# A change to a kernel

A Trainium2 kernel in raw Bass. Each change is traced through the code before it is run; then its result is given, and at the end why.

## The inputs

From the reference program:

~~~python
D_MODEL = 1024
BATCH = 1
SEQ = 256
DEPTH = 2
HEAD_DIM = 64
N_HEADS = D_MODEL // HEAD_DIM
N_HEADS_A = N_HEADS // 4
N_HEADS_B = N_HEADS // 4
N_HEADS_C = N_HEADS - N_HEADS_A - N_HEADS_B
WIDTH_A = N_HEADS_A * HEAD_DIM
WIDTH_B = N_HEADS_B * HEAD_DIM
WIDTH_C = N_HEADS_C * HEAD_DIM
DIFF_DIM = HEAD_DIM // 2
ROPE_THETA = 500000.0
ROPE_FRACTION = 4
Q_BLOCK = 128
MOBA_BLOCK = 256
MOBA_TOPK = 3
MOBA_Q_CHUNK = 32
DILATED_PATTERNS = ((128, 1), (512, 4), (2048, 16))
SW_BLOCK = 128
D_FF = ((8 * D_MODEL // 3 + 255) // 256) * 256
CONV_WIDTH = 3
EPS = 1e-6
NEG_INF = -1e30
DEPTH_2 = 1
SSM_WIDTH = D_MODEL // 2
SSM_GROUP = 16
SSM_GROUPS = SSM_WIDTH // SSM_GROUP
SSM_STATE = 64
DT_MIN = 1e-3
DT_MAX = 1e-1
ATTN_HEADS = 8
ATTN_KV_HEADS = 2
ATTN_WIDTH = ATTN_HEADS * HEAD_DIM
IDX_HEADS = 8
IDX_DIM = 32
TOPK_MAX = 256
ROPE_THETA_2 = 10000.0
NEG_BIG = -1e30
PEER_HEADS = 8
PEER_KEYS = 128
PEER_EXPERTS = PEER_KEYS * PEER_KEYS
PEER_KEY_DIM = 128
PEER_TOPK = 16
def setup_inputs(seed=0):
    out = dict(first_inputs(seed))
    for name, value in second_inputs(seed + 1).items():
        if name != "x":
            out[name + "_2"] = value
    return out
def setup_inputs(seed=0):
    import zlib
    import numpy as np
    out = dict(_drawn_inputs(seed))
    spreads = {}
    factors = {'a_re_2': 200.0,
     'norm_f_g_2': 22.961,
     'a_im_2': 32.4,
     'log_dt_2': 34.992,
     'b_re_2': 35.432,
     'b_im_2': 35.992,
     'c_re_2': 38.952,
     'c_im_2': 38.976}
    for name, (base, spread) in spreads.items():
        noise = np.random.default_rng([zlib.crc32(name.encode()), seed]).standard_normal(out[name].shape)
        drawn = base * np.exp(spread * noise) if base else spread * noise
        out[name] = __import__('jax').numpy.asarray(drawn.astype(out[name].dtype))
    for name, factor in factors.items():
        out[name] = (out[name] * factor).astype(out[name].dtype)
    return out
~~~

## The kernel

This version passes the check below. Parts that the changes do not touch are left out, as marked.

~~~python
import math
from contextlib import ExitStack
import numpy as np
import concourse.bass as bass
from concourse import mybir
F32 = mybir.dt.float32
F32R = mybir.dt.float32r
I32 = mybir.dt.int32
U32 = mybir.dt.uint32
BF16 = mybir.dt.bfloat16
ALU = mybir.AluOpType
ACTF = mybir.ActivationFunctionType
# ... lines 13 to 38 left out
    def up(self, *events):
        self.n += self.step
        for ev in events:
            self.values[ev] = self.n
        return self.sem
class Engine:
    def __init__(self, e, counting):
        self.e, self.counting, self.met = e, counting, {}
    def wait_ge(self, signal, *events):
        if not events:
            value = signal.n
        elif self.counting:
            value = 0
        else:
            value = max(signal.values[ev] for ev in events)
        if value > self.met.get(signal.name, 0):
            self.met[signal.name] = value
            self.e.wait_ge(signal.sem, value)
class Count:
    def then_inc(self, sem, n):
        return self
# ... lines 60 to 62 left out
    tensor_tensor = tensor_scalar = scalar_tensor_tensor = tensor_copy = tensor_reduce = op
    tensor_tensor_scan = tensor_tensor_reduce = copy_predicated = reciprocal = op
    max = max_index = match_replace = op
# ... lines 66 to 72 stand in the diff
            return where.enter_context(nc.sbuf_tensor(name, [128, n], dt))
        gcol_s = scoped(ctx, "gcol", 96)
        xs = scoped(ctx, "xs", 2048)
        ids = scoped(ctx, "ids", 128)
# ... lines 77 to 92 left out
        mix = scoped(sc_l, "mix", 2048)[:, :].rearrange("p (t d) -> p t d", t=2)
        att = scoped(sc_l, "att", 3072)[:, :]
        headtmp = scoped(sc_l, "headtmp", 512)[:, :]
# ... lines 96 to 121 left out
        banks = [ctx.enter_context(nc.psum_tensor(f"bank{i}", [128, 512], F32)) for i in range(8)]
        def signal(name, step=1):
            return Signal(ctx.enter_context(nc.semaphore(name)), name, step)
# ... lines 125 to 133 stand in the diff
            first[name] = len(plan)
            plan.extend(units)
        def quarters(w, split=True):
            return [(w[:, h * 1024:h * 1024 + 1024], 1024, split) for h in range(w.shape[1] // 1024)]
        WOUT = [(0, 0), (0, 1), (1, 0), (1, 1), (0, 2), (1, 2), (0, 3), (1, 3)]
        for L in range(DEPTH):
# ... lines 140 to 146 stand in the diff
        stage(("row", "n", 2), [(rows_d[5], 1024, False)])
        FILL = ["qqqq", "uqq", "qqk", "ugg", "ggg", "ugg", "ggg", "gg"]
        kinds = "u" + "".join(FILL) + "gggg"
        left = {"u": [(wu_d[n], 1024, False) for n in range(4)], "q": quarters(wqkv_d[0], False) + quarters(wqkv_d[1], False),
                "k": [(wqk_d, 320, False)], "g": sum([quarters(wga_d[n], False) for n in range(4)], [])}
        of_kind = {a: [len(plan) + i for i, b in enumerate(kinds) if b == a] for a in left}
        stage("wu", [left[a].pop(0) for a in kinds])
# ... lines 154 to 166 left out
        held, halves_of, before, halved = [], [], {}, {}
# ... lines 168 to 240 left out
        def sml(c, n):
            return sml_s[:, c:c + n]
# ... lines 243 to 248 stand in the diff
        maskC = con(K_MC, 512).rearrange("p (t k) -> p t k", t=2)
        maskD = con(K_MD, 512).rearrange("p (t k) -> p t k", t=2)
        pos_i = stat(2).bitcast(I32)
        neghalf = stat(8)
        ss, ms, rstd, rstg, sqg = stat(4), stat(2), stat(2), stat(2), stat(2)
# ... lines 254 to 256 left out
        ang, ra, rb, rn = stat(24), stat(24), stat(24), stat(24)
# ... lines 258 to 269 left out
        m8 = stat(8)
        convs = [sml(S_CONV + 176 * L, 176).rearrange("p (n j) -> p n j", j=4) for L in range(DEPTH)]
# ... lines 272 to 277 stand in the diff
        view = [qkv[:, :, 768 * g:768 * g + 512].rearrange("p t (u d) -> p t u d", d=32 if g == DIFF else 64) for g in range(4)]
        out_bank = {DIFF: (4, 7), DIL0: (4, 4), DIL1: (7, 7), CAUSAL: (4, 4)}
# ... lines 280 to 363 left out
        def RT(n):
# ... lines 365 to 368 left out
        S = RT(4096).rearrange("p (t n c) -> p t n c", t=2, n=16)
# ... lines 370 to 373 left out
        pos = RT(128).bitcast(U32).rearrange("p (h k) -> p h k", h=8)
# ... lines 375 to 393 left out
        bank_of = {}
        def ps(*item):
            return banks[bank_of[item]][:, :]
# ... lines 397 to 400 left out
        def quad(bank, n=4):
# ... lines 402 to 409 left out
        def sp(q):
            q.e.dma_start(x[:, 1, :], x_d[:, 1, :]).then_inc(x1_in.up("x"), 16)
# ... lines 412 to 419 left out
            q.e.dma_start(out_d[tcols(0), :], xg[:, 0, :]).then_inc(out_sent.up("first"), 16)
            q.wait_ge(dve_out, ("fin", 1))
            q.e.dma_start(out_d[tcols(1), out_half[0]], xg[:, 1, out_half[0]]).then_inc(out_sent.up("second"), 16)
            q.wait_ge(out_sent, "first", "second", "last")
        def pe(p):
            emptied = [None] * 8
            turn = [0]
# ... lines 427 to 429 left out
            def claim(b):
                if emptied[b]:
                    p.wait_ge(emptied[b][0], *emptied[b][1:])
# ... lines 433 to 449 left out
            def turned(st, src, ncol, ts, after, of=range(8)):
                for t in ts:
                    for k0, n in parts(st, 0, ncol // 4):
                        b = rot(of)
                        claim(b)
                        p.wait_ge(*after(t, k0 // 4))
                        for k in range(n):
                            m = p.e.transpose(banks[b][:, k * 128:k * 128 + 128], src[:, t, (k0 + k) * 128:(k0 + k + 1) * 128], ids[:, :])
# ... lines 458 to 463 stand in the diff
                        b = rot()
                        claim(b)
                        p.wait_ge(dve_out, ("nrm", st, t))
                        for k in range(4):
                            m = p.e.transpose(banks[b][:, k * 128:k * 128 + 128], src[:, t, (4 * q + k) * 128:(4 * q + k + 1) * 128], ids[:, :])
                        m.then_inc(pe_out.up(("T", st, t, q)), 1)
                        bank_of["T", st, t, q] = b
# ... lines 471 to 522 left out
            def ready_tokens(st):
                return lambda t, k: p.wait_ge(dve_out, ("hT", st, t, part_of(st, k)))
            def whole_at(st, t, q):
                p.wait_ge(dve_out if q else act_out, ("hT", st, t, q))
            def ready_whole(st):
                return lambda t, k: whole_at(st, t, k // 4)
            def ready_whole_both(st):
# ... lines 530 to 535 stand in the diff
                    claim(score_bank(i))
                    ready(i)
                for i in pair:
# ... lines 539 to 541 left out
                    emptied[b] = (dve_out, ("msk", tag, i))
# ... lines 543 to 564 left out
            def kept_streaming(n, b):
                claim(b)
                for k in range(n):
                    p.e.transpose(banks[b][:, 128 * (k % 4):128 * (k % 4) + 128], ids[:, :], ids[:, :])
            p.wait_ge(id_in, "id")
            turned(("n", 0), mix, 8, (0, 1), lambda t, q: (dve_out, ("nrm", ("n", 0), t, q)))
            for L in range(DEPTH):
# ... lines 572 to 575 left out
                def v_ready(i):
                    n = (1, 2, 4, 5)[maps1[i][8]]
                    p.wait_ge(dve_out, ("ev", "win", L, n, 0))
                    p.wait_ge(act_out, ("ev", "win", L, n, 1))
                def qk_turned(js, of=(0, 1)):
                    for j in js:
                        b = rot(of)
                        claim(b)
                        p.wait_ge(pool_out if j // 4 else dve_out, ("rope", L, j // 4))
# ... lines 585 to 590 left out
                def out_turned(g, of):
                    b = rot(of)
                    claim(b)
                    p.wait_ge(dve_out, ("mix", L, g))
# ... lines 595 to 627 left out
                def out_unit(j, halves, between=()):
                    n, h = WOUT[j]
                    i = first["wout", L] + j
                    for t in halves:
                        if t == 0:
                            unit(i)
                        b = (5, 6, 7, 1)[2 * n + t]
                        if h == 0:
                            claim(b)
                        m = mm3(banks[b][:, :], [hT(("n",), 2 * h + k, tcols(t)) for k in range(2)], [unit_pair(i, k, 2, slice(0, 512)) for k in range(2)], h == 0, h == 3,
                                lambda k: p.wait_ge(dve_out, ("mT", L, h)))
                        if h == 3:
                            bank_of[("wout", L), n, t] = b
                            emptied[b] = (dve_out, ("xa", L, t, n))
                            m.then_inc(pe_out.up(("mm", ("wout", L), n, t), ("used", i) if t else None), 1)
                        elif t:
                            m.then_inc(pe_out.up(("used", i)), 1)
                        if t == 0:
                            for c in between:
                                att_steps_of(c)
# ... lines 648 to 658 left out
                for j in range(6):
# ... lines 660 to 669 left out
                            out_turned(g, (0, 1))
                    if j == 5:
# ... lines 672 to 692 stand in the diff
                acc = [[rot() for _ in range(2)] for _ in range(2)]
                for f, t in down_order:
                    i = first["wdown", L] + f
                    if t == 0:
                        unit(i)
                    for n in range(2):
# ... lines 699 to 701 left out
                        p.wait_ge(pool_out, ("y", L, f))
# ... lines 703 to 760 left out
            def state_out(m):
# ... lines 762 to 766 left out
                p.wait_ge(pool_out, ("prod", 2 * m + 1))
# ... lines 768 to 775 left out
            def queries_turned(j):
# ... lines 777 to 782 left out
                elif j == 6:
                    p.wait_ge(pool_out, "ropeI")
# ... lines 785 to 838 left out
            up = by_tokens("wsu", range(first["wsu"], n_units), 2, 512, 2, 2, 0, lambda t, k: p.wait_ge(dve_out, ("glu", k // 2)), lambda n, t: (dve_out, ("gs", n, t)), of=(6, 7), whole=gt2)
            def attention_up(t, n):
                b = 2 * t + n
                for h in range(2):
# ... lines 843 to 847 left out
                    p.wait_ge(act_out, ("hT", "ya", t))
# ... lines 849 to 858 left out
            def ya_turned(t):
# ... lines 860 to 864 left out
                m.then_inc(pe_out.up(("T", "ya", t)), 1)
# ... lines 866 to 972 left out
        def act(a):
            def load(out, src, sig, ev):
                a.e.dma_start(out, src).then_inc(sig.up(ev), 16)
            at = [0]
            def stream(i):
                stream_up_to(until[i])
            def stream_up_to(last):
                while at[0] <= last:
                    u = at[0]
                    at[0] += 1
                    if plan[u][2]:
# ... lines 984 to 986 left out
                        a.e.activation(high_of(u), raw_of(u), ACTF.Copy).then_inc(act_hi.up(("hi", u)), 1)
            def do(out, src, f, ev, **kw):
                a.e.activation(out, src, f, **kw).then_inc(act_out.up(ev), 1)
            def squares(st, t, src, spare, n, *after):
                a.wait_ge(*after)
# ... lines 992 to 994 left out
            def stream_to_norm(st, first_u, row, buf, ev):
                for h in range(4):
# ... lines 997 to 1000 left out
                    if h == 3:
                        half_squares(st, 1, buf, 1, dve_out, ev + (1, 1))
                        turned(st, (0,), 2)
                    stream(first_u + h)
                stream(row)
                turned(st, (1,), 2)
            def turned(st, ts, nq):
                for t in ts:
# ... lines 1009 to 1014 stand in the diff
                if held_by(maps, i) is not None:
                    a.wait_ge(pe_out, ("eT", tag, held_by(maps, i) // 2 * 2))
                do(buf[:, 1024 + 256 * (i % NB):1024 + 256 * (i % NB) + 128 * nk], buf[:, 256 * (i % NB):256 * (i % NB) + 128 * nk], ACTF.Exp, ("ex", tag, i),
                   bias=mx[:, i:i + 1], scale=-1.0, accum_out=den[:, den_of(maps, i):den_of(maps, i) + 1])
            def weights_copied(tag, maps, buf, c):
                if pair_of(maps, c) and c // 2 % 2:
                    a.wait_ge(pe_out, ("eT", tag, c))
# ... lines 1022 to 1027 stand in the diff
            stream_up_to(first["win", 0])
            load(con_s[:, 0:K_W - 128], consts_d[:, 128:K_W], con_in, "con")
            load(sml(0, S_W), smalls_d, sml_in, "sml")
            turned(("n", 0), (0, ), 2)
            stream_up_to(first["win", 0] + 1)
            turned(("n", 0), (1, ), 2)
            stream(0)
            for L in range(DEPTH):
# ... lines 1036 to 1052 left out
                for k in range(24):
                    if k == 0 and L:
                        turned(("n", 1), (1,), 2)
                    if k % 4 == 3:
                        a.wait_ge(pe_out, ("mm", ("win", L), k // 4, 1))
                        do(qkv[:, 1, k // 4 * 512:k // 4 * 512 + 512], ps(("win", L), k // 4, 1), ACTF.Copy, ("ev", "win", L, k // 4, 1))
                    qk_turned(QK_TURNS[L].get(k, ()))
                    stream(first["win", L] + k)
                    if k == 0 and L == 0:
                        a.wait_ge(dve_out, "ra")
                        do(sinP, ra, ACTF.Sin, "sinP")
                        a.wait_ge(dve_out, "rb")
# ... lines 1065 to 1070 left out
                    if k == STATES[0] - 1 and L == 0:
                        a.wait_ge(sml_in, "sml")
# ... lines 1073 to 1078 left out
                for j in range(6):
# ... lines 1080 to 1092 left out
                    if j == 5:
                        for g in OUT_TURNS[5]:
# ... lines 1095 to 1109 stand in the diff
                def y_high(f):
                    a.wait_ge(pool_out, ("ym", L, f))
                    do(yTh[:, f, :], cb[f % 4][0], ACTF.Copy, ("yh", L, f))
                if L == 0:
                    do(sn, t16[0], ACTF.Sin, "sn")
                    do(sh, t16[0], ACTF.Sin, "sh", scale=0.5)
                    do(cn, t16[2], ACTF.Sin, "cn")
                for f in range(NTILE):
                    stream(first["wup", L] + 2 * f)
                    stream(first["wup", L] + 2 * f + 1)
                    if f >= 4:
# ... lines 1121 to 1131 stand in the diff
                for f, t in down_order:
                    if f == NTILE - 1 and L:
                        squares("g", t, x[:, t, :], hn2[:, t, :], 0, dve_out, ("xd", L, t, 1))
                        a.wait_ge(act_out, ("sq", "g", t, 0))
                        squares("g", t, mix[:, t, :], hn2[:, t, :], 1, dve_out, ("xg", t))
# ... lines 1137 to 1146 left out
            a.wait_ge(pe_out, ("used", first["wdown", 1] + NTILE - 1))
            a.e.dma_start(ssb[:, 0:1024], wsm_d[:, 0:1024]).then_inc(wsb_in.up("wsb"), 16)
            a.e.dma_start(cw, wsm_d[:, 1024:2048]).then_inc(wsc_in.up("wsc"), 16)
            for t in range(2):
                a.wait_ge(pe_out, ("T", ("n", 2), t, 0))
                do(hTw[:, 0:4, tcols(t)], quad(ps("T", ("n", 2), t, 0)), ACTF.Copy, ("hT", ("n", 2), t, 0))
# ... lines 1153 to 1160 left out
            def queries():
                for n in range(2):
                    for h in range(4):
                        if h == 3:
                            for t in range(2):
                                a.wait_ge(pe_out, ("mm", "wqkv", n, t))
                                do(proj[:, t, n * 512:(n + 1) * 512], ps("wqkv", n, t), ACTF.Copy, ("ev", "wqkv", n, t))
                        yield
            def index_queries():
                for t in range(2):
                    a.wait_ge(pe_out, ("mm", "wqk", 0, t))
                    do(proj[:, t, 1024:1064], ps("wqk", 0, t)[:, 0:40], ACTF.Copy, ("ev", "wqk", 0, t))
# ... lines 1173 to 1186 left out
            def index_scores(i):
                t, h = idx_of[i]
                a.wait_ge(pe_out, ("idx", i))
                a.wait_ge(pool_out, ("prod", N_REL))
                do(rel[t][:, h:8:4, :], ps("idx", i)[:, 0:256 * t + 256].rearrange("p (s k) -> p s k", s=2), ACTF.Relu, ("rel", i))
            fill = {"q": queries(), "k": index_queries(), "g": gates_projected()}
            for m, f in [(m, f) for m in range(8) for f in range(len(FILL[m]))]:
                if (m, f) == (N_ROPE + 1, 1):
                    a.wait_ge(pool_out, "ropeI")
# ... lines 1196 to 1198 left out
                    a.wait_ge(pool_out, "ropeK")
# ... lines 1200 to 1214 left out
            def ya_turned(t):
                a.wait_ge(pe_out, ("T", "ya", t))
                do(hTw[:, 0:4, tcols(t)], quad(banks[4 + t]), ACTF.Copy, ("hT", "ya", t))
            for c in range(0, 20, 2):
# ... lines 1219 to 1224 left out
                if c == C_GLU:
                    for t in range(2):
                        a.wait_ge(act_out, ("ev", "wga", 3, t))
# ... lines 1228 to 1244 left out
            a.wait_ge(dve_out, ("nrm", ("f", 2), 1, 1))
            a.e.dma_start(spill_d, xs[:, :]).then_inc(spilled.up("spill"), 16)
# ... lines 1247 to 1254 left out
                    do(S[:, t, n:n + 4, :], quad(ps("S", t, n)), ACTF.Copy, ("S", t, n))
# ... lines 1256 to 1282 left out
            for j in range(128):
# ... lines 1284 to 1287 left out
                if j == 4:
                    a.wait_ge(spilled, "spill")
                    a.wait_ge(dve_out, ("G", N_GR - 1))
                    a.e.dma_start(xs[:, :], spill_d).then_inc(back_in.up("back"), 16)
# ... lines 1292 to 1299 left out
            a.wait_ge(pool_out, ("rs", "o", 1))
            do(xg[:, 1, out_half[1]], xg[:, 1, out_half[1]], ACTF.Identity, ("fin", 1), scale=rstd[:, 1:2])
            a.wait_ge(act_out, ("fin", 1))
            a.e.dma_start(out_d[tcols(1), out_half[1]], xg[:, 1, out_half[1]]).then_inc(out_sent.up("last"), 16)
        def dve(v):
            at = [0]
            def stream(i):
                stream_up_to(until[i])
            def stream_up_to(last):
                while at[0] <= last:
                    u = at[0]
                    at[0] += 1
                    if plan[u][2] and lower[u] == "d":
                        v.wait_ge(act_hi, ("hi", u))
                        v.e.tensor_tensor(low_of(u), raw_of(u), high_of(u).bitcast(F32), ALU.subtract).then_inc(dve_lo.up(("lo", u)), 1)
            def tt(out, a, b, op, ev=None, alone=False):
                if not alone:
                    v.wait_ge(dve_out)
                v.e.tensor_tensor(out, a, b, op).then_inc(dve_out.up(ev), 1)
# ... lines 1319 to 1327 left out
            def copy(out, a, ev=None, alone=False):
                if not alone:
                    v.wait_ge(dve_out)
                v.e.tensor_copy(out, a).then_inc(dve_out.up(ev), 1)
# ... lines 1332 to 1337 left out
            def mean(st, t, halves=True):
                v.wait_ge(act_out, ("sq", st, t, 1 if halves else 0))
                if halves:
# ... lines 1341 to 1357 stand in the diff
                        halves_low(st, k, n, tcols(t), quad(ps("T", st, t, k), n), ("hTh", st, t, k), ("hT", st, t, k))
            def reduced(out, src, tmp, quarter, ev):
                ts(tmp, src, 1.0 / TWO_PI, quarter, ALU.mult, ALU.add)
                ts(tmp, tmp, MAGIC, None, ALU.add, None)
                ts(tmp, tmp, MAGIC, None, ALU.subtract, None)
# ... lines 1363 to 1369 left out
            def opening():
                v.wait_ge(pos_in, "pos")
                v.wait_ge(con_in, "con")
# ... lines 1373 to 1378 left out
                v.wait_ge(sml_in, "sml")
# ... lines 1380 to 1465 left out
            def masked(tag, maps, buf, i):
                nk, mask, scale, b = maps[i][0], maps[i][4], maps[i][5], score_bank(i)
# ... lines 1468 to 1479 left out
            def to_norm(st, tag, first_u, row, buf, ev):
                def added(n, t):
                    v.wait_ge(pe_out, ("mm", tag, n, t))
                    add_to_x(n, t, ps(tag, n, t), ev + (t, n))
# ... lines 1484 to 1508 left out
            for L in range(DEPTH):
                spare = [mix[:, t, c:c + 128] for t in range(2) for c in (768, 896)]
                def difference(t):
# ... lines 1512 to 1528 left out
                    v.wait_ge(pool_out, ("rs", DIFF, L, t))
# ... lines 1530 to 1567 left out
                def added(t, n):
                    v.wait_ge(pe_out, ("mm", ("wout", L), n, t))
                    add_to_x(n, t, ps(("wout", L), n, t), ("xa", L, t, n))
                for k in range(24):
                    if k == 0 and L:
                        turned(("n", 1), (1,), 2)
                        v.wait_ge(pe_out, ("mm", ("win", L), 0, 0))
                        copy(qkv[:, 0, 0:512], ps(("win", L), 0, 0), ("ev", "win", L, 0, 0), alone=True)
                    elif k == 0 or k % 4 == 3 and k > 3:
                        v.wait_ge(pe_out, ("mm", ("win", L), k // 4, 0))
                        copy(qkv[:, 0, k // 4 * 512:k // 4 * 512 + 512], ps(("win", L), k // 4, 0), ("ev", "win", L, k // 4, 0), alone=True)
# ... lines 1579 to 1584 left out
                    if k == 3:
                        v.wait_ge(act_out, "cosP", ("ev", "win", L, 0, 1))
# ... lines 1587 to 1589 left out
                for j in range(6):
# ... lines 1591 to 1602 left out
                        att_step(c)
                    if j == 5:
# ... lines 1605 to 1627 stand in the diff
                        col, c = convs[L][:, f + NTILE * half, :], cb[f % 4][half]
                        bank = ps("up", L, f)[:, 256 * half:256 * half + 256]
                        v.wait_ge(act_out, ("c", L, f, half))
                        stt(c[:, 1:256], bank[:, 0:255], col[:, 1:2], c[:, 1:256], ALU.mult, ALU.add)
                        stt(c[:, 2:256], bank[:, 0:254], col[:, 0:1], c[:, 2:256], ALU.mult, ALU.add, ("conv", L, f, half))
                    if L == 0 and f >= 2:
                        next(constants_, None)
                tables = phase_tables(L)
                for f, t in down_order:
# ... lines 1637 to 1640 left out
                    if f == NTILE - 1:
# ... lines 1642 to 1644 left out
                        if L:
# ... lines 1646 to 1651 left out
                            v.wait_ge(pool_out, ("rs", "g", t))
# ... lines 1653 to 1655 left out
                            v.wait_ge(pool_out, ("rs", ("n", 2), t))
# ... lines 1657 to 1659 left out
                            v.e.scalar_tensor_tensor(hn2[:, t, :], mix[:, t, :], sqg[:, t:t + 1], raw_of(row2), ALU.mult, ALU.mult
                                                     ).then_inc(dve_out.up(("nrm", ("n", 2), t), ("used", row2) if t else None), 1)
# ... lines 1662 to 1670 left out
            for t in range(2):
                v.wait_ge(pe_out, ("T", ("n", 2), t, 1))
                copy(hTw[:, 4:8, tcols(t)], quad(ps("T", ("n", 2), t, 1)), ("hT", ("n", 2), t, 1), alone=True)
            krb = kr.unsqueeze(2).broadcast_to([128, 16, 32])
            kib = ki.unsqueeze(2).broadcast_to([128, 16, 32])
            v.wait_ge(wsb_in, "wsb")
# ... lines 1677 to 1682 left out
            v.wait_ge(wsc_in, "wsc")
# ... lines 1684 to 1724 left out
            def scanned(n):
                if n:
                    v.wait_ge(pool_out, ("prod", n - 1))
# ... lines 1728 to 1732 left out
            for n in range(16):
                products_summed(n)
                scanned(n)
                if n == 2 * N_ROPE + 1:
                    cosA = con(K_CA, 64).rearrange("p (t f) -> p t f", t=2)
                    sinA = con(K_SA, 64).rearrange("p (t f) -> p t f", t=2)
                    v.wait_ge(act_out, ("ev", "wqkv", 1, 1))
# ... lines 1740 to 1799 left out
                    copy(S[:, t, n:n + 4, :], quad(ps("S", t, n)), ("S", t, n), alone=True)
# ... lines 1801 to 1846 left out
            def sel_turned(t):
                bank = banks[2 + t]
                v.wait_ge(pe_out, ("sel", t))
                v.wait_ge(spilled, "spill")
# ... lines 1851 to 1903 left out
            v.wait_ge(back_in, "back")
            v.wait_ge(slot_in[slot[first["row", "o"]]], ("raw", first["row", "o"]))
            row = raw_of(first["row", "o"])
            for t in range(2):
                for n in range(2):
                    half = out_half[n]
# ... lines 1910 to 1915 left out
            v.wait_ge(pool_out, ("rs", "o", 0))
            ts(xg[:, 0, :], xg[:, 0, :], rstd[:, 0:1], None, ALU.mult, None, ("fin", 0))
            v.wait_ge(pool_out, ("rs", "o", 1))
            ts(xg[:, 1, out_half[0]], xg[:, 1, out_half[0]], rstd[:, 1:2], None, ALU.mult, None, ("fin", 1))
        def pool(g):
            at = [0]
            def stream(i):
                while at[0] <= until[i]:
                    u = at[0]
                    at[0] += 1
                    if plan[u][2] and lower[u] == "p":
                        g.wait_ge(act_hi, ("hi", u))
                        g.e.tensor_tensor(low_of(u), raw_of(u), high_of(u).bitcast(F32), ALU.subtract).then_inc(pool_lo.up(("lo", u)), 1)
            def tt(out, a, b, op, ev=None, alone=False):
                if not alone:
                    g.wait_ge(pool_out)
                g.e.tensor_tensor(out, a, b, op).then_inc(pool_out.up(ev), 1)
# ... lines 1933 to 1935 left out
            def stream_to_norm(st, first_u, row):
                root(st, 0)
                g.wait_ge(dve_out, ("nrm", st, 0, 1))
                stream(first_u)
                root(st, 1)
                g.wait_ge(dve_out, ("nrm", st, 1, 1))
# ... lines 1942 to 1958 left out
            g.e.memset(neghalf, -0.5).then_inc(pool_out.up("neghalf"), 1)
            for t in range(2):
                root(("n", 0), t)
            g.wait_ge(dve_out, ("nrm", ("n", 0), 1, 1))
            stream(0)
            for L in range(DEPTH):
# ... lines 1965 to 1968 left out
                for k in range(24):
                    if k < 23:
                        stream(first["win", L] + k)
                    if k in ROPES and ROPES[k] != DIFF:
                        g.wait_ge(dve_out, ("ev", "win", L, k // 4, 0), ("rope", L, DIFF))
                        g.wait_ge(act_out, "cosP", ("ev", "win", L, k // 4, 1))
                        rope(view[ROPES[k]], 8, cosp[:, :, 4:12], sinp[:, :, 4:12], spare, ("rope", L, ROPES[k]))
                    if k == 23:
                        stream(first["win", L] + k)
                    if k in (15, 19):
# ... lines 1979 to 1990 stand in the diff
                for f in range(NTILE):
                    stream(first["wup", L] + 2 * f)
                    stream(first["wup", L] + 2 * f + 1)
                    g.wait_ge(act_out, ("silu", L, f))
                    g.wait_ge(dve_out, ("conv", L, f, 1))
                    tt(cb[f % 4][0], cb[f % 4][2], cb[f % 4][1], ALU.mult, ("ym", L, f))
# ... lines 1997 to 1999 left out
                for f, t in down_order:
                    if f == NTILE - 1:
                        if L:
                            root("g", t)
                            root(("n", 2), t)
                            g.wait_ge(dve_out, ("nrm", ("n", 2), t))
                        else:
                            root(("n", 1), t)
                            g.wait_ge(dve_out, ("nrm", ("n", 1), t, 1))
# ... lines 2009 to 2012 left out
            for n in range(16):
# ... lines 2014 to 2020 left out
                if n == 2 * N_ROPE + 1:
                    cosI = con(K_CI, 32).rearrange("p (t f) -> p t f", t=2)
                    sinI = con(K_SI, 32).rearrange("p (t f) -> p t f", t=2)
                    g.wait_ge(act_out, ("ev", "wqk", 0, 1))
# ... lines 2025 to 2027 left out
                    g.wait_ge(act_out, ("ev", "wqkv", 1, 1))
# ... lines 2029 to 2050 left out
        for engine in (pe, sp, act, dve, pool):
# ... lines 2052 to 2083 left out
        for dim, kc, ks in ((64, K_CA, K_SA), (32, K_CI, K_SI)):
# ... lines 2085 to 2097 left out
def feat(v):
    return v.reshape(-1, 128).T
def layout(i):
# ... lines 2101 to 2106 left out
    for l in range(DEPTH):
        cv = np.stack([feat(np.asarray(i["conv_w"][l][j])) for j in range(3)] + [feat(np.asarray(i["conv_b"][l]))], axis=2)
        s[:, S_CONV + 176 * l:S_CONV + 176 * l + 176] = cv.reshape(128, 176)
        for j, n in enumerate(("lambda_q1", "lambda_k1", "lambda_q2", "lambda_k2")):
            s[:, S_LAM + 128 * l + 32 * j:S_LAM + 128 * l + 32 * j + 32] = np.asarray(i[n])[l]
        s[:, S_GD + 64 * l:S_GD + 64 * l + 64] = np.asarray(i["g_diff"])[l]
    s[:, S_DSK:S_DSK + 4] = feat(np.asarray(i["d_skip_2"])[0])
    s[:, S_LDT:S_LDT + 16] = np.repeat(np.asarray(i["log_dt_2"])[0].reshape(16, 2), 64, axis=1).T
# ... lines 2115 to 2120 stand in the diff
    rows = np.concatenate([np.arange(s, s + 256) for s in (0, 512, 768, 256)])
    a["win"] = np.stack([slabs(w_in[l][:, cols], 512) for l in range(DEPTH)])
    a["wout"] = np.stack([slabs(np.asarray(i["w_out"])[l][rows], 512) for l in range(DEPTH)])
    up = np.asarray(i["w_up"]).reshape(DEPTH, 8, 128, 2, NTILE, 128)
    a["wup"] = up.transpose(0, 4, 3, 2, 1, 5).reshape(DEPTH, 2 * NTILE, 128, 1024)
    a["wdown"] = np.asarray(i["w_down"]).reshape(DEPTH, NTILE, 128, 1024)
# ... lines 2127 to 2146 left out
    a["wout2"] = slabs(np.asarray(i["w_out_2"])[0], 512)
    a["wpq"] = slabs(np.asarray(i["peer_wq_2"])[0], 128)
    keys = np.stack([np.asarray(i["peer_k1_2"])[0], np.asarray(i["peer_k2_2"])[0]], axis=1)
    a["keys"] = keys.reshape(16, 128, 128).transpose(2, 0, 1).reshape(128, 2048)
    u = np.asarray(i["peer_u_2"])[0].reshape(128, 128, 8, 128)
    a["ut"] = u.transpose(1, 3, 2, 0).reshape(128, 128, 1024)
# ... lines 2153 to 2159 stand in the diff
    from concourse.bass_utils import run_bass_kernel_spmd as _run
    nc = _bacc.Bacc("TRN2", target_bir_lowering=False, num_devices=1, dynamic_dma_scratch_size=1024)
    made = layout(inputs)
    arrays, args = {}, []
    for name in _ORDER:
# ... lines 2165 to 2172 left out
~~~

## The check

Each version is built for the chip and then run in the instruction-level simulator with its race detector on. The run must end, and the outputs must be finite and agree with the reference within bounds. A version can fail by a data race, a semaphore race, a deadlock, NaN or inf, wrong values, a read of memory that it has not written, or a refusal by the build. The simulator fills memory that was never written with NaN and refuses most reads of bytes that still belong to an earlier tile.

## Change 1, to the kernel above

~~~diff
--- before.py
+++ after.py
@@ -66,7 +66,7 @@
 def tcols(t):
     return slice(t * 128, (t + 1) * 128)
 ALLC = slice(0, 256)
-def program(nc, x_d, pos_d, consts_d, smalls_d, win_d, wout_d, wup_d, wdown_d, rows_d, wu_d, wqkv_d, wqk_d, wga_d, wsm_d,
+def program(nc, x_d, pos_d, consts_d, smalls_d, gcol_d, win_d, wout_d, wup_d, wdown_d, rows_d, wu_d, wqkv_d, wqk_d, wga_d, wsm_d,
             wglu_d, wsu_d, wau_d, wout2_d, wpq_d, keys_d, ut_d, vt_d, out_d, spill_d):
     with ExitStack() as ctx:
         def scoped(where, name, n, dt=F32):
@@ -125,9 +125,9 @@
         pe_out, act_out, dve_out, pool_out = [signal(n) for n in ("pe_out", "act_out", "dve_out", "pool_out")]
         act_hi, dve_lo, pool_lo = [signal(n) for n in ("act_hi", "dve_lo", "pool_lo")]
         slot_in = [signal(f"slot{i}_in", 16) for i in range(6)]
-        x0_in, x1_in, pos_in, id_in, con_in, sml_in, wsb_in, wsc_in, out_sent, spilled, back_in = [
-            signal(n, 16) for n in ("x0_in", "x1_in", "pos_in", "id_in", "con_in", "sml_in", "wsb_in", "wsc_in", "out_sent", "spilled", "back_in")]
-        signals = [pe_out, act_out, dve_out, pool_out, act_hi, dve_lo, pool_lo, x0_in, x1_in, pos_in, id_in, con_in, sml_in, wsb_in, wsc_in,
+        x0_in, x1_in, pos_in, id_in, g_in, con_in, sml_in, wsb_in, wsc_in, out_sent, spilled, back_in = [
+            signal(n, 16) for n in ("x0_in", "x1_in", "pos_in", "id_in", "g_in", "con_in", "sml_in", "wsb_in", "wsc_in", "out_sent", "spilled", "back_in")]
+        signals = [pe_out, act_out, dve_out, pool_out, act_hi, dve_lo, pool_lo, x0_in, x1_in, pos_in, id_in, g_in, con_in, sml_in, wsb_in, wsc_in,
                    out_sent, spilled, back_in] + slot_in
         plan, first = [], {}
         def stage(name, units):
@@ -140,7 +140,6 @@
             stage(("row", "n", L), [(rows_d[L], 1024, False)])
             stage(("win", L), sum([quarters(win_d[L, n]) for n in range(6)], []))
             stage(("wout", L), [quarters(wout_d[L, n])[h] for n, h in WOUT])
-            stage(("row", "f", L), [(rows_d[2 + L], 1024, False)])
             stage(("wup", L), [(wup_d[L, f], 1024, True) for f in range(2 * NTILE)])
             stage(("wdown", L), [(wdown_d[L, f], 1024, True) for f in range(NTILE)])
         stage(("row", "g"), [(rows_d[4], 1024, False)])
@@ -243,6 +242,15 @@
         def hT_of(st):
             o = 16 if st[0] == "f" else 0
             return [w[:, o:o + 2048].rearrange("p (k t) -> p k t", k=8) for w in (hh, hl)]
+        def gcol(st, k):
+            return gcol_s[:, 8 * (st[1] + 2 * (st[0] == "f")) + k:8 * (st[1] + 2 * (st[0] == "f")) + k + 1]
+        def blocks(st, t):
+            return ((0, 2), (2, 2), (4, 2), (6, 2)) if st[0] == "f" and t else ((0, 4), (4, 4))
+        def block_of(st, t, k):
+            return [(k0, n) for k0, n in blocks(st, t) if k0 <= k < k0 + n][0]
+        def turned_block(st, t, k):
+            k0 = block_of(st, t, k)[0]
+            return ps("T", st, t, k0)[:, (k - k0) * 128:(k - k0) * 128 + 128]
         def hT(st, k, cols):
             return [w[:, k, cols] for w in hT_of(st)]
         iota = con(K_IOTA, 128)
@@ -272,6 +280,7 @@
         cb = [[att[:, 768 * s + 256 * j:768 * s + 256 * j + 256] for j in range(3)] for s in range(4)]
         ta = headtmp[:, 0:256].rearrange("p (h d) -> p h d", h=4)
         tb = headtmp[:, 256:512].rearrange("p (h d) -> p h d", h=4)
+        root_rows, root_cols = headtmp[:, 0:256], headtmp[:, 256:512]
         NB = 4
         DIFF, DIL0, DIL1, CAUSAL = range(4)
         qk_cols = [768 * g + 128 * j for g in range(4) for j in range(4)]
@@ -458,6 +467,15 @@
                         m.then_inc(pe_out.up(("T", st, t, k0)), 1)
                         bank_of["T", st, t, k0] = b
                         emptied[b] = (dve_out, ("hT", st, t, k0))
+            def x_turned(st, t, k0, b, *after):
+                claim(b)
+                p.wait_ge(*after)
+                n = block_of(st, t, k0)[1]
+                for k in range(k0, k0 + n):
+                    m = p.e.transpose(banks[b][:, (k - k0) * 128:(k - k0) * 128 + 128], x[:, t, k * 128:(k + 1) * 128], ids[:, :])
+                m.then_inc(pe_out.up(("T", st, t, k0)), 1)
+                bank_of["T", st, t, k0] = b
+                emptied[b] = (dve_out, ("hT", st, t, k0 + n - 1))
             def turned_whole(st, src, ts):
                 for t in ts:
                     for q in range(2):
@@ -530,6 +548,8 @@
                 return lambda k: (whole_at(st, 0, k // 4), whole_at(st, 1, k // 4))
             def ready_both(st):
                 return lambda k: p.wait_ge(dve_out, ("hT", st, 0, part_of(st, k)), ("hT", st, 1, part_of(st, k)))
+            def ready_blocks(st):
+                return lambda k: p.wait_ge(dve_out, ("hT", st, 0, k), ("hT", st, 1, k))
             def scores(tag, maps, c, ready):
                 pair = pair_of(maps, c)
                 for i in pair:
@@ -672,21 +692,36 @@
                         for g in OUT_TURNS[5]:
                             out_turned(g, (0, ))
                     out_unit(j, (0, 1), between)
-                for t in range(2):
-                    for j in (6, 7):
-                        out_unit(j, (t, ))
-                kept_streaming(8, 0)
-                for t, n in ((0, 22), (1, 6)):
-                    turned(("f", L), mix, 8, (t, ), lambda t, q: (dve_out, ("nrm", ("f", L), t, q)), of=(2, 3, 4, 5, 7))
-                    kept_streaming(n, 0)
+                st = ("f", L)
+                out_unit(6, (0, ))
+                out_unit(7, (0, ))
+                out_unit(6, (1, ))
+                free = ((0, 2, 3, 4, 7, 1), (0, 2, 5, 7, 6, 1))[L]
+                x_turned(st, 0, 0, free[0], dve_out, ("xa", L, 0, 0))
+                out_unit(7, (1, ))
+                x_turned(st, 1, 0, free[1], dve_out, ("xa", L, 1, 0))
+                x_turned(st, 1, 2, free[2], dve_out, ("xa", L, 1, 0))
+                x_turned(st, 0, 4, free[3], dve_out, ("xa", L, 0, 1))
+                x_turned(st, 1, 4, free[4], dve_out, ("xa", L, 1, 1))
+                x_turned(st, 1, 6, free[5], dve_out, ("xa", L, 1, 1))
+                turn[0] += 6
                 for f in range(NTILE):
+                    if f == 1:
+                        b = free[0]
+                        claim(b)
+                        p.wait_ge(dve_out, ("rb", st))
+                        for t in range(2):
+                            m = p.e.transpose(banks[b][:, tcols(t)], root_rows[:, tcols(t)], ids[:, :])
+                        m.then_inc(pe_out.up(("RT", st)), 1)
+                        bank_of["RT", st] = b
+                        emptied[b] = (dve_out, ("R", st))
                     b = rot()
                     claim(b)
                     for half in range(2):
                         i = first["wup", L] + 2 * f + half
                         unit(i)
                         m = mm3(banks[b][:, 256 * half:256 * half + 256], [unit_pair(i, k, 8, tcols(0)) for k in range(8)],
-                                [hT(("f", L), k, ALLC) for k in range(8)], True, True, ready_both(("f", L)))
+                                [hT(("f", L), k, ALLC) for k in range(8)], True, True, ready_blocks(("f", L)))
                         m.then_inc(pe_out.up(("used", i), ("up", L, f, half)), 1)
                     bank_of["up", L, f] = b
                     emptied[b] = (dve_out, ("conv", L, f, 1))
@@ -1009,6 +1044,11 @@
                     for k, n in parts(st, 0, nq):
                         a.wait_ge(pe_out, ("T", st, t, k))
                         do(hT_of(st)[0][:, k:k + n, tcols(t)], quad(ps("T", st, t, k), n), ACTF.Copy, ("hTh", st, t, k))
+            def x_high(st, t, ks):
+                for k in ks:
+                    a.wait_ge(pe_out, ("T", st, t, block_of(st, t, k)[0]))
+                    a.wait_ge(g_in, "g")
+                    do(hT_of(st)[0][:, k, tcols(t)], turned_block(st, t, k), ACTF.Identity, ("hTh", st, t, k), scale=gcol(st, k))
             def exps(tag, maps, buf, i):
                 nk, scale = maps[i][0], maps[i][5]
                 a.wait_ge(dve_out, ("msk", tag, i))
@@ -1022,6 +1062,7 @@
                     do(*turned_pair(maps, buf, c), ACTF.Copy, ("eTc", tag, c))
             load(x[:, 0, :], x_d[:, 0, :], x0_in, "x")
             load(ids[:, :], consts_d[:, 0:128], id_in, "id")
+            load(gcol_s[:, 0:32], gcol_d, g_in, "g")
             load(pos_i, pos_d, pos_in, "pos")
             for t in range(2):
                 squares(("n", 0), t, x[:, t, :], mix[:, t, :], 0, (x0_in, x1_in)[t], "x")
@@ -1095,15 +1136,16 @@
                             out_turned(g)
                     stream(first["wout", L] + j)
                 st, ev = ("f", L), ("xa", L)
+                stream(first["wout", L] + 6)
+                x_high(st, 0, range(4))
                 half_squares(st, 0, mix, 0, dve_out, ev + (0, 0))
+                x_high(st, 1, range(4))
+                x_high(st, 0, range(4, 8))
+                x_high(st, 1, range(4, 8))
                 half_squares(st, 0, mix, 1, dve_out, ev + (0, 1))
-                stream(first["wout", L] + 6)
                 half_squares(st, 1, mix, 0, dve_out, ev + (1, 0))
                 half_squares(st, 1, mix, 1, dve_out, ev + (1, 1))
-                turned(st, (0,), 2)
                 stream(first["wout", L] + 7)
-                stream(first["row", "f", L])
-                turned(st, (1,), 2)
                 if L:
                     a.wait_ge(dve_out, ("phase", 0))
                     do(tab_half[0], tab_half[0], ACTF.Sin, ("tab", 0), scale=SIN_SCALE)
@@ -1121,11 +1163,10 @@
                         a.wait_ge(pool_out, ("y", L, f - 4))
                     for half in range(2):
                         col = convs[L][:, f + NTILE * half, :]
-                        a.wait_ge(pe_out, ("up", L, f, 1))
+                        a.wait_ge(dve_out, ("upR", L, f))
                         do(cb[f % 4][half], ps("up", L, f)[:, 256 * half:256 * half + 256], ACTF.Identity, ("c", L, f, half), scale=col[:, 2:3], bias=col[:, 3:4])
-                        if half == 0:
-                            a.wait_ge(dve_out, ("conv", L, f, 0))
-                            do(cb[f % 4][2], cb[f % 4][0], ACTF.Silu, ("silu", L, f))
+                    a.wait_ge(dve_out, ("conv", L, f, 0))
+                    do(cb[f % 4][2], cb[f % 4][0], ACTF.Silu, ("silu", L, f))
                     if f:
                         y_high(f - 1)
                 y_high(NTILE - 1)
@@ -1341,17 +1382,23 @@
                     ts(ms[:, t:t + 1], ss[:, 2 * t + 1:2 * t + 2], ss[:, 2 * t:2 * t + 1], EPS, ALU.add, ALU.add, ("ms", st, t))
                 else:
                     ts(ms[:, t:t + 1], ss[:, 2 * t:2 * t + 1], EPS, None, ALU.add, None, ("ms", st, t))
-            def scale(st, t, buf, row, qs=(0, 1)):
+            def scale(st, t, buf, row):
                 v.wait_ge(pool_out, ("rs", st, t))
                 v.wait_ge(slot_in[slot[row]], ("raw", row))
                 v.wait_ge(dve_out)
-                for q in qs:
+                for q in range(2):
                     half = slice(512 * q, 512 * q + 512)
                     v.e.scalar_tensor_tensor(buf[:, t, half], x[:, t, half], rstd[:, t:t + 1], raw_of(row)[:, half], ALU.mult, ALU.mult
                                              ).then_inc(dve_out.up(("nrm", st, t, q), ("used", row) if t and q else None), 1)
             def halves_low(st, k0, n, cols, src, hi, ev):
                 v.wait_ge(act_out, hi)
                 tt(hT_of(st)[1][:, k0:k0 + n, cols], src, hT_of(st)[0][:, k0:k0 + n, cols].bitcast(F32), ALU.subtract, ev, alone=True)
+            def x_low(st, t, ks):
+                for k in ks:
+                    v.wait_ge(act_out, ("hTh", st, t, sum(block_of(st, t, k)) - 1))
+                    v.wait_ge(g_in, "g")
+                    v.e.scalar_tensor_tensor(hT_of(st)[1][:, k, tcols(t)], turned_block(st, t, k), gcol(st, k), hT_of(st)[0][:, k, tcols(t)].bitcast(F32),
+                                             ALU.mult, ALU.subtract).then_inc(dve_out.up(("hT", st, t, k)), 1)
             def turned(st, ts_, nq, q0=0):
                 for t in ts_:
                     for k, n in parts(st, q0, nq):
@@ -1605,23 +1652,30 @@
                         for g in OUT_TURNS[5]:
                             out_turned(g)
                     stream(first["wout", L] + j)
-                st, row = ("f", L), first["row", "f", L]
+                st = ("f", L)
                 added(0, 0)
                 added(0, 1)
+                added(1, 0)
+                x_low(st, 0, range(4))
+                added(1, 1)
+                x_low(st, 1, range(4))
+                for k in range(4, 8):
+                    for t in range(2):
+                        x_low(st, t, (k, ))
                 stream(first["wout", L] + 6)
+                stream(first["wout", L] + 7)
                 mean(st, 0)
-                added(1, 0)
-                scale(st, 0, mix, row, (0,))
-                added(1, 1)
-                scale(st, 0, mix, row, (1,))
                 mean(st, 1)
-                turned(st, (0,), 1)
-                scale(st, 1, mix, row)
-                turned(st, (0,), 2, 1)
-                turned(st, (1,), 2)
-                stream(first["wout", L] + 7)
-                stream(row)
+                v.wait_ge(pool_out, ("rs", st, 0), ("rs", st, 1))
+                copy(root_rows.rearrange("p (a n) -> p a n", a=2), rstd[:, 0:2].unsqueeze(2).broadcast_to([128, 2, 128]), ("rb", st))
                 for f in range(NTILE):
+                    if f == 0:
+                        stream(first["wup", L])
+                        v.wait_ge(pe_out, ("RT", st))
+                        copy(root_cols, ps("RT", st)[:, 0:256], ("R", st))
+                    both = ps("up", L, f)[:, :].rearrange("p (h t) -> p h t", h=2)
+                    v.wait_ge(pe_out, ("up", L, f, 1))
+                    tt(both, both, root_cols.unsqueeze(1).broadcast_to([128, 2, 256]), ALU.mult, ("upR", L, f))
                     stream(first["wup", L] + 2 * f)
                     stream(first["wup", L] + 2 * f + 1)
                     for half in range(2):
@@ -1979,12 +2033,10 @@
                         difference_root(k // 4 - 3)
                 for j in range(6):
                     stream(first["wout", L] + j)
+                stream(first["wout", L] + 6)
                 for t in range(2):
                     root(("f", L), t)
-                    g.wait_ge(dve_out, ("nrm", ("f", L), t, 1))
-                stream(first["wout", L] + 6)
                 stream(first["wout", L] + 7)
-                stream(first["row", "f", L])
                 def y_low(f):
                     g.wait_ge(act_out, ("yh", L, f))
                     tt(yTl[:, f, :], cb[f % 4][0], yTh[:, f, :].bitcast(F32), ALU.subtract, ("y", L, f))
@@ -2115,6 +2167,7 @@
     s[:, S_ARE:S_ARE + 16] = np.asarray(i["a_re_2"])[0].reshape(16, 128).T
     s[:, S_AIM:S_AIM + 16] = np.asarray(i["a_im_2"])[0].reshape(16, 128).T
     a["smalls"] = s
+    a["gcol"] = np.concatenate([feat(np.asarray(g)) for g in (i["g_mix"][0], i["g_mix"][1], i["g_ffn"][0], i["g_ffn"][1])], axis=1)
     w_in = np.asarray(i["w_in"])
     starts = (0, 256, 512, 1536, 2048, 2560, 1792, 2304, 2816, 768, 1024, 1280)
     cols = np.concatenate([np.arange(s, s + 256) for s in starts])
@@ -2153,7 +2206,7 @@
     v = np.asarray(i["peer_v_2"])[0].reshape(128, 128, 1024)
     a["vt"] = v.transpose(1, 0, 2)
     return a
-_ORDER = ["x", "pos", "consts", "smalls", "win", "wout", "wup", "wdown", "rows", "wu", "wqkv", "wqk", "wga", "wsm", "wglu", "wsu",
+_ORDER = ["x", "pos", "consts", "smalls", "gcol", "win", "wout", "wup", "wdown", "rows", "wu", "wqkv", "wqk", "wga", "wsm", "wglu", "wsu",
           "wau", "wout2", "wpq", "keys", "ut", "vt"]
 def kernel(**inputs):
     import concourse.bacc as _bacc
~~~

### Trace

1. The diff, hunk by hunk.
 - `program` gains `gcol_d`, and semaphore `g_in` (step 16) joins the list.
 - The stage `("row","f",L)` is dropped.
 - Helpers `gcol`, `blocks`, `block_of`, `turned_block` are added.
 - `root_rows`/`root_cols` are named as the two halves of `headtmp` (256 columns each).
 - PE gets `x_turned` and `ready_blocks`. The f transposes now read `x` into the banks of `free`, an RT transpose comes at f == 1, and `turn` rises by 6.
 - ACT gets `x_high`, the load of `gcol_s[:, 0:32]`, a new order of squares and streams, a wait on `upR`, and Silu moved behind both halves.
 - DVE gets `x_low`, `rb`, `R` and `upR`, and loses `scale` and `turned` for f.
 - Pool loses its `nrm` waits and the row stream.
 - `layout` and `_ORDER` gain `gcol`.

2. Column gains. `gcol_s` is already allocated, 96 wide. The array is four `feat` results of [128, 8], so [128, 32]. For ("f", 1), `gcol` gives 8*(1+2)+k = 24..31, which is `g_ffn[1]`. ACT's load raises `g_in`, and both readers (`x_high`, `x_low`) wait for it. The argument lies after `smalls` both in `program` and in `_ORDER`.

3. Could the f operand overwrite the attention operand while `out_unit` still reads it? `hT_of` places f at offset 16 of the same `hh`/`hl`. The T(0,0) transposes stand before `out_unit(7, (1,))`. That call reads h = 3, so k = 6, 7 at t = 1: columns 1664..1791 and 1920..2047. The writes released by T(0,0) are k = 0..3 at t = 0, topping out at 16+768+127 = 911, hence disjoint. T(1,0) and the rest are issued after `out_unit(7, (1,))`, and the Trainium skill's TensorE page states that matmuls complete in program order. The overlap is avoided.

4. `x_turned` against the adds to x. Blocks 0..3 use columns 0..511 and wait on `("xa", L, t, 0)`; blocks 4..7 wait on `("xa", L, t, 1)`. The matching adds need units 6 and 7. `xa(0,0)`, `xa(0,1)` and `xa(1,0)` need `out_unit(6,(0,))`, `out_unit(7,(0,))` and `out_unit(6,(1,))`, all ahead of the first transpose. `xa(1,1)` needs `out_unit(7,(1,))`, which waits on nothing from `x_low`. There is no cycle.

5. Banks of these transposes. Output banks are (5, 6, 7, 1) by 2n+t. For L = 0, bank 7 is reused at `free[4]` with `emptied` = xa(0,1), and bank 1 at `free[5]` with xa(1,1). For L = 1, banks 5, 7, 6, 1 wait on xa(0,0), xa(0,1), xa(1,0), xa(1,1). `claim` covers each.

6. Do ACT and DVE meet in a transposed bank? `x_low` waits on `("hTh", st, t, sum(block_of(st, t, k)) - 1)`. Block (0, 4) gives event 3 and block (6, 2) gives 7, the last ACT read of that bank. DVE therefore enters only when ACT has left. Its operands are one PSUM tensor, one SBUF tensor and a [128, 1] scalar, which are legal.

7. `ready_blocks` asks for `("hT", st, t, k)` for k = 0..7. DVE emits t = 0 k 0..3, t = 1 k 0..3, then 4..7 for both. Every name exists.

8. Root row. `mean` runs for both t, pool's `root` runs for both, DVE waits on both `rs` and broadcasts into `root_rows` as `rb`. PE transposes [token, copy] into [copy, token], so column t*128+j holds that token's root. `upR` multiplies both halves before the convolution bias, so the algebra agrees with normalising x first. The next writer of these `headtmp` halves on DVE comes after DVE waited for RT.

9. Can RT deadlock? DVE at f = 0 waits on RT before `upR` 0; PE issues RT after the f = 0 matmuls, whose operands do not need `upR`. `claim(free[0])` waits on hT(0, 3) unless `rot()` took bank 0 for f = 0, in which case it would wait on conv 0. The body of `rot` and the turn count are left out. The banks outside `free` are 5, 6 for L = 0 and 3, 4 for L = 1, so the lists look made to leave the next turns free. No printed line shows bank 0 being taken.

10. Streams. DVE calls `stream(wout+6)` and `stream(wout+7)` after the adds, then `stream(first["wup", L])` before RT. For f = 1 it waits on up(1, 1) having streamed through wup+1. Whether that reaches unit wup+3 depends on `until`, which is left out. Pool streams wout+6 ahead of the roots, and the roots need only `ms`. No cycle can be shown.

11. The convolution. The old ACT order was: half 0 Identity, wait conv 0, Silu, half 1 Identity. The wait `a.wait_ge(dve_out, ("conv", L, f, 0))` therefore stood between DVE's reads of half 0 and ACT's read of half 1. The new order is `do(... half 0 ..., ("c", L, f, 0))`, then at once `do(... half 1 ...)`, and only afterwards the wait on conv 0.

12. The machine at L = 0, f = 0. After `upR` = done, ACT reads `ps("up",0,0)[:, 0:256]` and raises `("c",0,0,0)`. DVE's `v.wait_ge(act_out, ("c", L, f, half))` with half 0 is now met, and its `stt` reads `bank[:, 0:255]` of that 2 KiB bank. ACT meanwhile reads `[:, 256:512]` of the same bank, all 128 partitions. Does anything hold ACT? Its second wait on `("upR", L, f)` is already met. Does anything hold DVE? It asks for half 0 only. Nothing orders the two.

13. Is this harmless because both only read? The Trainium skill's PSUM page says no: ScalarE-read against VectorE-read in one bank and quadrant raises the collision, even at disjoint columns, and returns wrong data. The pattern repeats for all 22 tiles and both layers.

14. SBUF around the moved Silu: `cb[f % 4][2]` is written after conv 0, pool waits on silu and conv 1, and reuse from f = 4 waits on y(f-4). Those bytes stay ordered.

15. Weighing. Addresses, names and values hold up in the new normalisation. `rot` and `until` are unseen and convict nothing. The fault met first is the lost wait between the two halves of an up bank, likely from f = 0 because ACT's second Identity follows directly. The remaining doubt is whether the race detector counts two reads of disjoint columns as a bank conflict. The forecast is a PSUM bank conflict between ACT and DVE.

Verdict before the run: it fails with a data race (chance of passing: 38 in 100).

### Result

The version failed with a data race.

~~~text
PsumBankConflict: PSUM bank conflict (core 0): DVE READ(bank5) and the earlier Activation READ(bank5) both use PSUM bank 5, partitions 0-31, and nothing orders them: the earlier instruction is Activation instruction #150 and engine DVE is only synchronized with Activation instructions through #149.
Prior Instruction I-1394 : ACT Activation out=[dt.float32@att_set+256:[[3072, 128], [1, 256]]] in=[dt.float32@bank5_set+256:[[512, 128], [1, 256]], dt.float32@sml_set+91:[[896, 128], [1, 1]], dt.float32@sml_set+90:[[896, 128], [1, 1]], 0] func=ActivationFunctionType.Identity  update:S[act_out]++1
Current Instruction I-4260 : DVE TensorScalarPtr wait:S[dve_out]>=183 out=[dt.float32@att_set+1:[[3072, 128], [1, 255]]] in=[dt.float32@bank5_set:[[512, 128], [1, 255]], dt.float32@sml_set+1:[[896, 128], [1, 1]], dt.float32@att_set+1:[[3072, 128], [1, 255]]] op0=AluOpType.mult reverse0=False op1=AluOpType.add reverse1=False apply_transpose=False is_tensor_scalar_addr=False is_scalar_tensor_tensor=True is_tensor_tensor_scan=False negate_second_output=False  update:S[dve_out]++1
~~~

## Trying a fix

Steps 11 and 12 found it: Activation #150 is half 1's Identity reading bank5+256, DVE I-4260 is half 0's first `stt`, and #149 is half 0's Identity. DVE must wait for `("c", L, f, 1)` before either half; this keeps the moved Silu.

~~~diff
--- before.py
+++ after.py
@@ -1682,5 +1682,5 @@
                         col, c = convs[L][:, f + NTILE * half, :], cb[f % 4][half]
                         bank = ps("up", L, f)[:, 256 * half:256 * half + 256]
-                        v.wait_ge(act_out, ("c", L, f, half))
+                        v.wait_ge(act_out, ("c", L, f, 1))
                         stt(c[:, 1:256], bank[:, 0:255], col[:, 1:2], c[:, 1:256], ALU.mult, ALU.add)
                         stt(c[:, 2:256], bank[:, 0:254], col[:, 0:1], c[:, 2:256], ALU.mult, ALU.add, ("conv", L, f, half))
~~~

Both Identity reads of an up bank now finish before DVE's first `stt` on it, and both already follow `upR`, so the pair is ordered for every f and L. ACT asks for conv 0 only after half 1, so no cycle arises, and PE reclaims the bank after conv 1. What remains is what the first fault may have hidden: the left-out `rot` and `until` for later tiles, and layer 1's bank list. Chance of passing: 83 in 100.

The patched version passed the check.

The pass confirms that the conflict is gone in the simulator; the patched version was not run on a chip. The patch cures the fault by ordering the reads and keeps the moved Silu. It gives up the overlap of half 0's `stt` with half 1's Identity. "DVE must wait" is too strong: ACT waiting on conv 0 before half 1 would order the pair too. The printed code shows no second place to mend.

## Why change 1 failed

Two engines that read one PSUM bank and quadrant must be ordered, even at disjoint columns; the checker enforces this, and the Trainium skill's PSUM page reports the same of the hardware. Before the change, `a.wait_ge(dve_out, ("conv", L, f, 0))` between the Identities gave that order. A chip is open to the same fault: such reads, where they overlap in time, raise `PSUM_COLLISION` and can return wrong data.

The trace in hindsight. The forecast was right, with the right cause: steps 11 to 13 carry it.

Recounted, 911, 1664..1791, 1920..2047, the banks outside `free` (5, 6 and 3, 4), gain columns 24..31 and 22 tiles hold.

The result settles the doubt of step 15: the checker does count two reads of disjoint columns. Bank 5 for f = 0 at L = 0 settles step 9's question there, since bank 0 was not taken. The pass of the patched version settles the deadlock doubts of steps 9 and 10 for the simulator, in both layers. Those steps rested on the left-out `rot` and `until`; step 8's next `headtmp` writer also leans on left-out lines. The trace named no second fault.

To carry over. When a wait is moved out of a loop over parts of one PSUM bank, check whether it also kept two engines from using that bank at once. On trn2, accesses by any two of TensorE, ScalarE and VectorE to one bank and quadrant need an order, in either direction, even for two reads and even at disjoint columns.
